# A change to a kernel

A Trainium2 kernel in Tile for eight cores. Each change is traced through the code before it is run; then its result is given, and at the end why.

## The inputs

From the reference program:

~~~python
D_MODEL = 1024
BATCH = 1
SEQ = 512
DEPTH = 1
DEC_BATCH = 1
DEC_SEQ = 1024
PAST_LEN = 128
D_MIX = D_MODEL
D_HYENA = D_MIX // 2
D_RET = D_MIX - D_HYENA
HYENA_ORDER = 2
N_RET_HEADS = 4
RET_HEAD_DIM = D_RET // N_RET_HEADS
RET_CHUNK = 128
D_FF = 2816
FILT_EMB = 33
FILT_BANDS = (FILT_EMB - 1) // 2
FILT_HIDDEN = 64
ROPE_BASE = 10000.0
NORM_EPS = 1e-6
HYENA_TARGET = 1e-2
FAST_DECAY_PCT = 0.3
SLOW_DECAY_PCT = 1.5
D_IN = (HYENA_ORDER + 1) * D_HYENA + 4 * D_RET
kernel_name = 'hybrid_hyena_retention_encoder'
~~~

The reference program's inputs, by name, type and shape, before any split over the cores:

~~~text
x_prompt: bfloat16 [1, 512, 1024]
x_sample: bfloat16 [1, 1024, 1024]
ffn1_pre_g: bfloat16 [1, 1024]
ffn1_w1: bfloat16 [1, 1024, 2816]
ffn1_w3: bfloat16 [1, 1024, 2816]
ffn1_w2: bfloat16 [1, 2816, 1024]
ffn1_post_g: bfloat16 [1, 1024]
mix_pre_g: bfloat16 [1, 1024]
w_in: bfloat16 [1, 1024, 3584]
short_w: bfloat16 [1, 3, 1536]
short_b: bfloat16 [1, 1536]
filt_w1: bfloat16 [1, 33, 64]
filt_b1: bfloat16 [1, 64]
filt_w2: bfloat16 [1, 64, 64]
filt_b2: bfloat16 [1, 64]
filt_w3: bfloat16 [1, 64, 64]
filt_b3: bfloat16 [1, 64]
filt_w4: bfloat16 [1, 64, 2048]
filt_freq: bfloat16 [1, 64]
hyena_bias: bfloat16 [1, 2, 512]
ret_log_decay_f: bfloat16 [1, 4]
ret_log_decay_b: bfloat16 [1, 4]
w_out: bfloat16 [1, 1024, 1024]
mix_post_g: bfloat16 [1, 1024]
ffn2_pre_g: bfloat16 [1, 1024]
ffn2_w1: bfloat16 [1, 1024, 2816]
ffn2_w3: bfloat16 [1, 1024, 2816]
ffn2_w2: bfloat16 [1, 2816, 1024]
ffn2_post_g: bfloat16 [1, 1024]
~~~

## The kernel

This version passes the check below. Parts that the changes do not touch are left out, as marked.

~~~python
import math
from contextlib import ExitStack
import ml_dtypes
import numpy as np
import concourse.bass as bass
import concourse.tile as tile
from concourse import mybir
from concourse.libnrt import ArmIdentity
from concourse.kernels.custom_comms.operand import get_peer_info
from concourse.kernels.custom_comms.mesh import (
    tile_mesh_allgather_device,
    tile_mesh_alltoall_device,
)
BF = mybir.dt.bfloat16
I32 = mybir.dt.int32
F32 = mybir.dt.float32
AF = mybir.ActivationFunctionType
OP = mybir.AluOpType
GROUPS = [list(range(8))]
EPS = 1e-6
D = 1024
FF = 2816
NFT = FF // 128
NT = 192
ALL8 = ("core_a", "core_b", "hbm")
MAGIC = 12582912.0
LNEXP = "natural_log_exp_and_others"
ACT = mybir.EngineType.Activation
def input_shard_spec():
    return {
        "x_prompt": (None, ALL8, None),
        "x_sample": (None, ALL8, None),
        "hyena_bias": (None, None, ALL8),
        "ret_log_decay_f": (None, ("core_a", "core_b")),
        "ret_log_decay_b": (None, ("core_a", "core_b")),
    }
def _bf(a):
    return np.ascontiguousarray(np.asarray(a, dtype=np.float32).astype(ml_dtypes.bfloat16))
def _f32(a):
    return np.ascontiguousarray(np.asarray(a, dtype=np.float32))
def _dft(L):
    H = L // 2
# ... lines 43 to 50 left out
    T = H // 128
    def pack(ms):
        a = np.stack(ms)
        return a.reshape(4, T, 128, H).transpose(2, 0, 1, 3).reshape(128, 4 * T * H)
    return pack([m[o] for o in order]), pack([m[o].T for o in order])
def _tables():
# ... lines 57 to 66 left out
    coef = np.zeros((128, 12, 3))
    for base, L in ((0, 1024), (8, 512)):
        ks = np.concatenate([np.arange(0, L, 2), np.arange(1, L, 2)]) + 0.5
# ... lines 70 to 78 left out
    for j in range(6):
        L = 1024 if j < 4 else 512
# ... lines 81 to 99 left out
    rot = np.zeros((8, 128, 2, 192))
# ... lines 101 to 113 left out
def kernel(tc, ins, outs):
    nc = tc.nc
    pid = nc.partition_id()
    PE, V, S, G, SP = nc.tensor, nc.vector, nc.scalar, nc.gpsimd, nc.sync
    tab = {k: nc.inline_tensor(v, name="tab_" + k) for k, v in _tables().items()}
    stack = ExitStack()
    order = tc.manual_schedule(engines={mybir.EngineType.SP})
    with order, stack, nc.allow_non_contiguous_dma(reason="small vectors"):
        P = stack.enter_context(tc.sbuf_pool(name="persist", bufs=1))
        W = stack.enter_context(tc.sbuf_pool(name="wts", bufs=8))
        N = stack.enter_context(tc.sbuf_pool(name="norm", bufs=2))
# ... lines 125 to 127 left out
        def mmt(shape, dt=F32):
            return psM.tile(shape, dt, name="mm", tag="m")
        def flt(shape, dt=F32):
            return psS.tile(shape, dt, name="fl", tag="s")
        def acct(shape):
            return psA.tile(shape, F32, name="acc", tag="a")
        def sst(shape=(128, NT)):
            return psS.tile(list(shape), F32, name="ss", tag="s")
        def wt(shape):
            return W.tile(shape, BF, name="w", tag="w")
        xs = P.tile([128, D], BF, name="xs", tag="xs")
        xp = P.tile([64, D], BF, name="xp", tag="xp")
        mats = P.tile([128, 768], BF, name="mats")
        ident, mean10, anti, swp, ones, mean7 = (mats[:, i * 128 : (i + 1) * 128] for i in range(6))
        A = stack.enter_context(tc.sbuf_pool(name="act", bufs=4))
        class Ffn:
            def __init__(self, nm, wt):
                self.wt = wt
                self.w1 = ins[nm + "_w1"][0].rearrange("(k p) f -> p k f", p=128)
                self.w3 = ins[nm + "_w3"][0].rearrange("(k p) f -> p k f", p=128)
                self.w2 = ins[nm + "_w2"][0].rearrange("(f p) d -> p f d", p=128)
                self.xg = self.rs = None
                self.Y = [acct([128, 2, NT]) for _ in range(4)]
                self.pend = []
                self.w = {}
                self.hook = lambda half: None
                self.mid = None
            def down(self):
                f, a, w2c, j = self.pend.pop(0)
                for dk in range(8):
                    PE.matmul(
                        self.Y[dk // 2][:, dk % 2, :],
                        w2c[:, j, dk * 128 : (dk + 1) * 128],
                        a[:],
                        start=(f == 0 and dk % 2 == 0),
                        stop=(f == NFT - 1),
                        skip_group_check=True,
                    )
            def load(self, c, part):
                if part == 0:
                    self.w[c] = [self.wt([128, 8, 256]), self.wt([128, 8, 256]), self.wt([128, 2, D])]
                if part < 2:
                    src = (self.w1, self.w3)[part][:, :, c * 256 : (c + 1) * 256]
                else:
                    src = self.w2[:, 2 * c : 2 * c + 2, :]
                SP.dma_start(out=self.w[c][part][:], in_=src)
            def chunk(self, c):
                if c not in self.w:
                    for part in range(3):
                        self.load(c, part)
                for j in range(2):
                    self.tile(c, j)
            def tile(self, c, j):
                w1c, w3c, w2c = self.w[c]
                ps = mmt([128, 2, NT])
                for i, w in enumerate((w1c, w3c)):
                    if i == 1 and self.mid:
                        self.mid()
                        self.mid = None
                    for k in range(8):
                        PE.matmul(ps[:, i, :], w[:, k, j * 128 : (j + 1) * 128], self.xg[:, k, :], start=(k == 0), stop=(k == 7))
                t1 = A.tile([128, NT], F32, name="t1", tag="t1")
                V.tensor_tensor(t1[:], ps[:, 0, :], self.rs[:], OP.mult)
                s = A.tile([128, NT], BF, name="s", tag="s")
                S.activation(s[:], t1[:], AF.Silu)
                a = A.tile([128, NT], BF, name="a", tag="a")
                V.tensor_tensor(a[:], ps[:, 1, :], s[:], OP.mult)
                self.pend.append((2 * c + j, a, w2c, j))
                self.hook(2 * (2 * c + j))
                if len(self.pend) > 2:
                    self.down()
                self.hook(2 * (2 * c + j) + 1)
            def finish(self, filler=None):
                preload(self.pend[-1][1])
                if filler:
                    while len(self.pend) > 1:
                        self.down()
                    filler()
                for dk in range(8):
                    for f, a, w2c, j in self.pend:
                        PE.matmul(
                            self.Y[dk // 2][:, dk % 2, :],
                            w2c[:, j, dk * 128 : (dk + 1) * 128],
                            a[:],
                            start=False,
                            stop=(f == NFT - 1),
                            skip_group_check=True,
                        )
        gst0 = P.tile([8, 128], BF, name="gst0")
        gst = P.tile([40, 128], BF, name="gst")
        gst2 = P.tile([16, 128], BF, name="gst2")
        brow = P.tile([128, 192], BF, name="brow")
        ctab = P.tile([128, 486], F32, name="ctab")
        rot = ctab[:, 0:384].rearrange("p (a b) -> p a b", a=2)
        coef, misc, sel = ctab[:, 384:420], ctab[:, 420:422], ctab[:, 422:486]
        lgt = P.tile([128, 2], BF, name="lgt")
        hbr = P.tile([1, 2, 64], BF, name="hbr")
        wst = ExitStack()
        W1 = wst.enter_context(tc.sbuf_pool(name="wts1", bufs=13))
        Q = wst.enter_context(tc.sbuf_pool(name="filt", bufs=1))
        win = Q.tile([128, 12, 64], F32, name="win")
        zf = Q.tile([66, 2, 768], BF, name="zf", tag="gp")
        fw1 = Q.tile([66, 128], BF, name="fw1")
        fw2 = Q.tile([128, 128], BF, name="fw2")
        fw3 = Q.tile([128, 128], BF, name="fw3")
        fw4 = Q.tile([128, 2, 256], BF, name="fw4")
        def wt1(shape):
            return W1.tile(shape, BF, name="w1", tag="w1")
        names = ["ffn1_pre_g", "ffn1_post_g", "mix_pre_g", "mix_post_g", "ffn2_pre_g", "ffn2_post_g"]
        S.dma_start(out=mats[:, 0:256], in_=tab["mats"][:, 0:256])
        SP.dma_start(out=xs[:], in_=ins["x_sample"][0])
        SP.dma_start(out=xp[:], in_=ins["x_prompt"][0])
        S.dma_start(out=gst0[:], in_=ins[names[0]][0].rearrange("(a b) -> a b", b=128))
        for i, n in enumerate(names[1:]):
            G.dma_start(out=gst[8 * i : 8 * i + 8, :], in_=ins[n][0].rearrange("(a b) -> a b", b=128))
        epsb = P.tile([128, 1], F32, name="epsb")
        one1 = P.tile([128, 1], F32, name="one1")
        dum = P.tile([128, 1], F32, name="dum")
# ... lines 246 to 251 left out
        wz = P.tile([128, 512], BF, name="wz", tag="sq")
# ... lines 253 to 258 left out
        def later(out, in_):
            tiny.append((out, in_))
# ... lines 261 to 275 left out
        later(ctab[:], tab["ctab"][bass.ds(pid, 1), :, :].rearrange("o p a -> (o p) a"))
        later(win[:], tab["win"][bass.ds(pid, 1), :, :].rearrange("o p (a b) -> (o p) a b", a=12))
        later(hbr[:], ins["hyena_bias"][:, :, :])
        for c in range(4):
            for part in range(3):
                ffn1.load(c, part)
                for _ in range(3):
                    if tiny and (c, part) > (1, 0):
                        o, i_ = tiny.pop(0)
                        SP.dma_start(out=o, in_=i_)
        for i in range(3):
            G.dma_start(out=gst2[3 * i : 3 + 3 * i, :], in_=sw[:, bass.ds((pid // 2) * 128 + 512 * i, 128)])
# ... lines 288 to 292 left out
        for i in range(3):
            G.dma_start(
                out=brow[:, i * 64 : i * 64 + 64], in_=sb[0:1, bass.ds(pid * 64 + 512 * i, 64)].broadcast_to([128, 64])
            )
        xT = P.tile([128, 8, NT], F32, name="xT")
        idf = P.tile([128, 128], F32, name="idf")
        onef = P.tile([128, 128], F32, name="onef")
        G.memset(onef[:], 1.0)
        G.tensor_copy(idf[:], ident)
        gT = P.tile([128, 72], F32, name="gT")
        gps = mmt([128, 8], BF)
        PE.transpose(gps[:], gst0[:], ident[0:8, 0:8])
        V.tensor_copy(gT[:, 0:8], gps[:])
        def rstd_row(out, x, floor):
            l = N.tile([128, NT], F32, name="ln", tag="ln")
            S.activation(l[:], x, AF.Ln, bias=floor)
            S.activation(out, l[:], AF.Exp, scale=-0.5)
        def preload(like):
            with tc.manual_schedule(engines={ACT}):
                S.copy(dum[0 : like.shape[0], :], like[:, 0:1])
                S.preload_act_table_set(LNEXP)
        def tok_sums(ss, sq, k):
            PE.matmul(ss[:], mean10, sq[:, k, :], start=(k == 0), stop=(k == 7))
        def rms(ss, tagn):
            rs = P.tile([128, NT], F32, name="rs" + tagn)
            es = P.tile([128, NT], F32, name="es" + tagn)
            rstd_row(rs[:], ss, epsb[:])
            V.tensor_scalar(es[:], ss, EPS, EPS, OP.add, OP.mult)
            return rs, es
        def keep_clock(w, n):
            ps = mmt([128, 512])
            for _ in range(n):
                PE.matmul(ps[:], w[:, 0, 0:128], w[:, 0, 0:512], start=True, stop=True)
        def first_norm():
            xg = P.tile([128, 8, NT], BF, name="xg1", tag="xg")
            sq = P.tile([128, 8, NT], BF, name="sq1", tag="sq")
            ss = sst()
            banks = []
            for b in range(2):
                ps = psA.tile([128, 4, NT], BF, name="tp", tag="a")
# ... lines 333 to 341 left out
            def rest():
                for k in range(8):
                    tok_sums(ss, sq, k)
                ffn1.rs, ffn1.es = rms(ss[:], "1")
                V.tensor_copy(xT[:, 0:4, :], banks[0][:])
                S.copy(xT[:, 4:8, :], banks[1][:])
            ffn1.xg, ffn1.mid = xg, rest
        def prenorm(x, gcol, tagn):
            xg = P.tile([128, 8, NT], BF, name="xg" + tagn, tag="xg")
            sq = P.tile([128, 8, NT], BF, name="sq" + tagn, tag="sq")
            ss = sst()
            for k in range(8):
# ... lines 354 to 356 left out
                else:
                    S.activation(sq[:, k, :], x[:, k, :], AF.Square)
                tok_sums(ss, sq, k)
            rs, es = rms(ss[:], tagn)
            return xg, rs, es
        def postnorm(Y, x, g, es, tagn):
            sq = P.tile([128, 8, NT], BF, name="sqp" + tagn, tag="sq")
            ss = sst()
            for b in range(4):
                o = sq[:, 2 * b : 2 * b + 2, :]
                S.activation(o, Y[b][:], AF.Square)
                for j in range(2):
                    k = 2 * b + j
                    tok_sums(ss, sq, k)
            sc = N.tile([128, NT], F32, name="sc", tag="sc")
            if es is not None:
                x2 = N.tile([128, NT], F32, name="x2", tag="x2")
                V.tensor_tensor(x2[:], ss[:], es, OP.add)
                rstd_row(sc[:], x2[:], 0.0)
            else:
                rstd_row(sc[:], ss[:], epsb[:])
            for k in range(8):
                t = N.tile([128, NT], F32, name="t", tag="t", bufs=3)
                V.scalar_tensor_tensor(t[:], Y[k // 2][:, k % 2, :], g[:, k : k + 1], sc[:], OP.mult, OP.mult)
                (V if k % 2 == 0 else G).tensor_tensor(x[:, k, :], x[:, k, :], t[:], OP.add)
        lg = P.tile([128, 2], F32, name="lg")
        g05 = P.tile([128, 16], F32, name="g05")
        frq = P.tile([128, 1], F32, name="frq")
        bfr = P.tile([128, 3], F32, name="bfr")
        dsc = P.tile([128, 9, 64], BF, name="dsc")
        TS = P.tile([128, 1920], BF, name="TS", tag="xs")
        TP = P.tile([64, 960], BF, name="TP", tag="xp")
        KT = P.tile([128, 2, 2, 12, 64], BF, name="KT")
        FW = P.tile([128, 10240], BF, name="FW")
        def fview(t, T):
            base, H = (0, 512) if T == 4 else (8192, 256)
            return t[:, base : base + 4 * T * H].rearrange("p (m t h) -> p m t h", m=4, t=T)
        sdg = [wt([128, 6, 256]) for _ in range(2)]
        def side():
# ... lines 396 to 410 left out
            for li, w in enumerate((fw1, fw2, fw3)):
                y = Q.tile([128, 768], F32, name="fy", tag="fy")
# ... lines 413 to 418 left out
                kk = Q.tile([128, 768], F32, name="fk", tag="fk")
                V.tensor_scalar(kk[:], y[:], MAGIC, MAGIC, OP.add, OP.subtract)
                V.tensor_tensor(y[:], y[:], kk[:], OP.subtract)
                two_pi = 2 * math.pi * (1 - 1e-6)
                hi = Q.tile([128, 768], BF, name="fhi", tag="fhi%d" % (li % 2))
                if li < 2:
                    S.activation(kk[:], y[:], AF.Sin, scale=two_pi)
                    lo = Q.tile([128, 768], BF, name="flo", tag="flo")
# ... lines 427 to 432 left out
            hw = Q.tile([128, 12, 4, 64], BF, name="hw", tag="hw")
            ab = Q.tile([128, 12, 256], BF, name="ab", tag="ab")
            for j in range(6):
                yield
                ps = flt([128, 2, 4, 64])
                PE.matmul(ps[:].rearrange("p a b c -> p (a b c)"), h3[:, j * 128 : (j + 1) * 128], fw4[:].rearrange("p a b -> p (a b)"), start=True, stop=True)
                for gr in range(2):
                    V.tensor_tensor(
                        hw[:, 2 * j + gr], ps[:, gr], win[:, 2 * j + gr, :].unsqueeze(1).broadcast_to([128, 4, 64]), OP.mult
                    )
                S.activation(ab[:, 2 * j : 2 * j + 2, :], hw[:, 2 * j : 2 * j + 2].rearrange("p a b c -> p a (b c)"), AF.Abs)
            halves = ((0, 8, 1.0 / 4096), (8, 12, 1.0 / 2048))
            dg = {}
            for (j0, j1, sc) in halves:
                yield
                ss = sst((128, 2))
                for u in range(2):
                    for j in range(j0, j1):
                        PE.matmul(
                            ss[:, u : u + 1],
                            ab[:, j, u * 128 : (u + 1) * 128],
                            ones[:, 0:1],
                            start=(u == 0 and j == j0),
                            stop=(j == j1 - 1),
                            skip_group_check=True,
                        )
                rn = Q.tile([128, 2], F32, name="rn", tag="rn")
                V.reciprocal(rn[:], ss[:])
                V.tensor_scalar(rn[:], rn[:], sc, None, OP.mult)
                dgr = dg[j0] = Q.tile([128, 256], F32, name="dgr", tag="dgr%d" % j0)
                for u in range(2):
                    V.tensor_scalar(dgr[:, u * 128 : (u + 1) * 128], idf[:], rn[:, u : u + 1], None, OP.mult)
            for (j0, j1, sc) in halves:
                yield
                rps = sst((128, 256))
                PE.matmul(rps[:], onef[:], dg[j0][:], start=True, stop=True)
                rnw = Q.tile([128, 256], F32, name="rnw", tag="rnw")
                S.copy(rnw[:], rps[:])
                for jj in range(j0, j1, 2):
                    hj = hw[:, jj : jj + 2].rearrange("p a b c -> p a (b c)")
                    (G if jj % 4 else V).tensor_tensor(hj, hj, rnw[:].unsqueeze(1).broadcast_to([128, 2, 256]), OP.mult)
                row = hw[0:1, j0].rearrange("p (o d) c -> p o d c", d=2)
                V.scalar_tensor_tensor(row[:, :, 0, :], hbr[:], sc, row[:, :, 0, :], OP.mult, OP.add)
                V.memset(row[:, :, 1, :], 0.0)
            yield
            gp = Q.tile([128, 12, 2, 2, 64], BF, name="gp", tag="gp")
            hv = hw[:].rearrange("p j (o d) c -> p j o d c", d=2)
            V.tensor_tensor(gp[:, :, 0], hv[:, :, :, 0, :], hv[:, :, :, 1, :], OP.add)
            V.tensor_tensor(gp[:, :, 1], hv[:, :, :, 0, :], hv[:, :, :, 1, :], OP.subtract)
            gv = gp[:].rearrange("p (j g) a o c -> p j g (a o c)", g=2)
            sd = sdg
            V.tensor_tensor(sd[0][:], gv[:, :, 0, :], gv[:, :, 1, :], OP.add)
            V.tensor_tensor(sd[1][:], gv[:, :, 0, :], gv[:, :, 1, :], OP.subtract)
        steps = side()
        when = (7, 9, 11, 16, 18, 22, 24, 28, 29, 30, 31, 32, 33, 34, 35, 36, 37, 38)
        ffn1.hook = lambda half: next(steps, None) if half in when else None
        with tc.manual_schedule(engines={mybir.EngineType.PE}):
            first_norm()
            for c in range(11):
# ... lines 492 to 494 left out
                if c == 6:
                    for i in range(5):
                        SP.dma_start(out=FW[:, i * 2048 : (i + 1) * 2048], in_=tab["dft_f"][:, i * 2048 : (i + 1) * 2048])
                for j in range(2):
                    ffn1.tile(c, j)
            assert next(steps, 0) == 0
        fsteps = [(T, j0, kt0, eo, kt) for (T, j0, kt0) in ((4, 0, 0), (2, 4, 8)) for eo in range(2) for kt in range(T)]
        fps = {}
        def spectrum(i):
            T, j0, kt0, eo, kt = fsteps[i]
            fv = fview(FW, T)
            ps = fps[i] = mmt([128, 2, 2, 128])
            for pm in range(2):
                for nt in range(T):
                    PE.matmul(
                        ps[:, pm].rearrange("p a b -> p (a b)"),
                        fv[:, 2 * pm + eo, nt, kt * 128 : (kt + 1) * 128],
                        sdg[(eo + pm) % 2][:, j0 + nt, :],
                        start=(nt == 0),
                        stop=(nt == T - 1),
                    )
        def twiddle(i):
            T, j0, kt0, eo, kt = fsteps[i]
            ps = fps.pop(i)
            ki = kt0 + eo * T + kt
            m = A.tile([128, 2, 192], F32, name="mk", tag="mk", bufs=2)
            mv = m[:].rearrange("p a b -> p (a b)")[:, 0:256]
            S.mul(mv, ps[:].rearrange("p a b c -> p (a b c)")[:, 128:384], coef[:, 3 * ki + 1 : 3 * ki + 2])
            for ri in range(2):
                V.scalar_tensor_tensor(
                    KT[:, ri, :, ki, :],
                    ps[:, ri, ri].rearrange("p (o c) -> p o c", o=2),
                    coef[:, 3 * ki + 2 * ri : 3 * ki + 2 * ri + 1],
                    mv[:, 128 - 128 * ri : 256 - 128 * ri].rearrange("p (o c) -> p o c", o=2),
                    OP.mult,
                    OP.add,
                )
        wst.close()
        mst = ExitStack()
        M = mst.enter_context(tc.sbuf_pool(name="mix", bufs=1, reuse_waits="tile"))
        IW = M.tile([128, 10240], BF, name="IW")
        win_ = ins["w_in"][0].rearrange("(k p) c -> p k c", p=128)
        sendH = M.tile([128, 8, 576], BF, name="sendH", tag="c1")
        recvH = M.tile([128, 8, 576], BF, name="recvH", tag="c2")
        xst = ExitStack()
        WX = xst.enter_context(tc.sbuf_pool(name="wtsx", bufs=6, reuse_waits="tile"))
        def win_cols(c0):
            if 1536 <= c0 < 1536 + 6 * 256:
                w = WX.tile([128, 8, 256], BF, name="wx", tag="wx")
            else:
                w = wt([128, 8, 256])
            SP.dma_start(out=w[:], in_=win_[:, :, c0 : c0 + 256])
            return w
        def proj(w, j):
            ps = acct([128, NT])
            for k in range(8):
                PE.matmul(ps[:], w[:, k, j * 128 : (j + 1) * 128], xg2[:, k, :], start=(k == 0), stop=(k == 7))
            return ps
        hw_ = [win_cols(c * 256) for c in range(6)]
        for i in range(5):
            SP.dma_start(out=IW[:, i * 2048 : (i + 1) * 2048], in_=tab["dft_i"][:, i * 2048 : (i + 1) * 2048])
        rw = [win_cols(1536 + c * 256) for c in range(8)]
        def decays():
            nlb = A.tile([128, 1], F32, name="nlb", tag="nlb", bufs=1)
            V.tensor_scalar(nlb[:], lg[:, 1:2], -1.0, None, OP.mult)
            iot = M.tile([128, 960], F32, name="iot", tag="rr")
            G.iota(iot[:], [[1, 960]], base=0, channel_multiplier=-1, allow_small_or_imprecise_dtypes=True)
            for (tl, np_, off, sh, col) in ((TS, 128, 896, 64, 0), (TP, 64, 448, 32, 1)):
                a0, a1 = off - sh, off + np_
                for c0 in range(0, tl.shape[1], 960):
                    io = iot[0:np_, :]
                    mb = A.tile([128, 3], F32, name="mb", tag="mb", bufs=3)
                    V.tensor_scalar(mb[:, 0:1], misc[:, col : col + 1], float(c0 - off), None, OP.add)
                    V.tensor_scalar(mb[:, 1:2], mb[:, 0:1], lg[:, 0:1], None, OP.mult)
                    V.tensor_scalar(mb[:, 2:3], mb[:, 0:1], nlb[:], None, OP.mult)
                    mb = mb[0:np_, :]
                    e0, e1 = min(max(a0 - c0, 0), 960), min(max(a1 - c0, 0), 960)
                    o = tl[:, c0 : c0 + 960]
                    if e0 > 0:
                        S.activation(o[:, 0:e0], io[:, 0:e0], AF.Exp, scale=nlb[0:np_, :], bias=mb[:, 2:3])
                    if e1 < 960:
                        S.activation(o[:, e1:960], io[:, e1:960], AF.Exp, scale=lg[0:np_, 0:1], bias=mb[:, 1:2])
                    if e1 > e0:
                        d = A.tile([128, 2, 192], F32, name="dd", tag="mk", bufs=2)
                        d1, d2 = d[0:np_, 0, 0 : e1 - e0], d[0:np_, 1, 0 : e1 - e0]
                        V.tensor_scalar(d1, io[:, e0:e1], mb[:, 0:1], 0.0, OP.add, OP.max)
                        V.tensor_scalar(d2, io[:, e0:e1], mb[:, 0:1], 0.0, OP.add, OP.min)
                        V.tensor_scalar(d2, d2, nlb[0:np_, :], None, OP.mult)
                        V.scalar_tensor_tensor(d1, d1, lg[0:np_, 0:1], d2, OP.mult, OP.add)
                        S.activation(o[:, e0:e1], d1, AF.Exp)
        with tc.manual_schedule(engines={mybir.EngineType.PE, mybir.EngineType.DVE, ACT}):
            ffn1.finish(lambda: spectrum(0))
            Y, g = ffn1.Y, g05[:, 0:8]
            xg2 = P.tile([128, 8, NT], BF, name="xg2", tag="xg")
            sqa = P.tile([128, 8, NT], BF, name="sqa", tag="sq")
            sqb = M.tile([128, 8, NT], BF, name="sqb", tag="c3")
            for b in range(4):
                S.activation(sqa[:, 2 * b : 2 * b + 2, :], Y[b][:], AF.Square)
            spectrum(1)
            twiddle(0)
            ss = sst()
            for k in range(8):
                tok_sums(ss, sqa, k)
            spectrum(2)
            x2 = N.tile([128, NT], F32, name="x2", tag="x2")
            sc = N.tile([128, NT], F32, name="sc", tag="sc")
            V.tensor_tensor(x2[:], ss[:], ffn1.es[:], OP.add)
            rstd_row(sc[:], x2[:], 0.0)
            twiddle(1)
            spectrum(3)
            twiddle(2)
            ss = sst()
            for p in range(4):
                for k in (2 * p, 2 * p + 1):
                    t = N.tile([128, NT], F32, name="t", tag="t", bufs=3)
                    V.scalar_tensor_tensor(t[:], Y[p][:, k % 2, :], g[:, k : k + 1], sc[:], OP.mult, OP.mult)
                    (V if k % 2 == 0 else G).tensor_tensor(xT[:, k, :], xT[:, k, :], t[:], OP.add)
                for k in (2 * p, 2 * p + 1):
                    S.activation(xg2[:, k, :], xT[:, k, :], AF.Copy, scale=gT[:, 16 + k : 17 + k])
                    if k % 2 == 0 and p < 3:
                        G.tensor_tensor(sqb[:, k, :], xT[:, k, :], xT[:, k, :], OP.mult)
                    else:
                        S.activation(sqb[:, k, :], xT[:, k, :], AF.Square)
                spectrum(4 + p)
                twiddle(3 + p)
                if p:
                    tok_sums(ss, sqb, 2 * p - 2)
                    tok_sums(ss, sqb, 2 * p - 1)
            spectrum(8)
            twiddle(7)
            tok_sums(ss, sqb, 6)
            tok_sums(ss, sqb, 7)
            rs2, es2 = rms(ss[:], "2")
            rs2b = rs2[:].unsqueeze(1).broadcast_to([128, 2, NT])
            for m in range(12):
                ps = proj(hw_[m // 2], m % 2)
                if m < 3:
                    spectrum(9 + m)
                if m < 4:
                    twiddle(8 + m)
                pr = m % 4
                V.tensor_tensor(
                    sendH[:, 2 * pr : 2 * pr + 2, (m // 4) * NT : (m // 4 + 1) * NT],
                    ps[:].unsqueeze(1).broadcast_to([128, 2, NT]),
                    rs2b,
                    OP.mult,
                )
                if m == 4:
                    rt = M.tile([128, 4, NT], F32, name="rt", tag="rt")
                    V.tensor_tensor(rt[:, 0], rot[:, 0], rs2[:], OP.mult)
                    V.tensor_tensor(rt[:, 1], rot[:, 1], rs2[:], OP.mult)
                    for i in range(2):
                        V.scalar_tensor_tensor(rt[:, 2 + i], rt[:, i], 128.0**-0.5, rs2[:], OP.mult, OP.mult)
                if m == 6:
                    decays()
        tile_mesh_alltoall_device(tc, recvH[:], sendH[:], replica_groups=GROUPS)
        sendR = M.tile([128, 8, 544], BF, name="sendR", tag="c3")
        recvR = M.tile([128, 8, 544], BF, name="recvR", tag="rr")
        G.memset(sendR[64:128, :, 416:544], 0.0)
        def rot_in(qk, h):
            ps = proj(rw[2 * qk + h // 2], h % 2)
            ab2 = A.tile([128, 2, NT], BF, name="rab", tag="rab", bufs=3)
            V.tensor_tensor(ab2[:], ps[:].unsqueeze(1).broadcast_to([128, 2, NT]), rt[:, 2 * qk : 2 * qk + 2], OP.mult)
            return ab2
        def rot_out(qk, h, ab2):
            ps2 = mmt([128, NT])
            PE.matmul(ps2[:], ident, ab2[:, 0], start=True, stop=False)
            PE.matmul(ps2[:], swp, ab2[:, 1], start=False, stop=True)
            if qk == 0:
                S.copy(sendR[:, 2 * h : 2 * h + 2, 0:64], ps2[:, 0:128].rearrange("p (a b) -> p a b", a=2))
                S.copy(sendR[:, 2 * h : 2 * h + 2, 64:96], ps2[:, 128:192].rearrange("p (a b) -> p a b", a=2))
            else:
                S.copy(sendR[:, 2 * h : 2 * h + 2, 96:288], ps2[:].unsqueeze(1).broadcast_to([128, 2, NT]))
        prev = None
        for qk in range(2):
# ... lines 670 to 674 left out
        rot_out(*prev)
        wv = rw[4:6]
        for (o, n, c0, np_) in ((0, 128, 288, 128), (128, 64, 416, 64)):
            ps = mmt([128, 512])
            for hh in range(2):
                for k in range(8):
                    PE.matmul(
                        ps[0:np_, hh * 256 : hh * 256 + 256], xg2[:, k, o : o + n], wv[hh][:, k, :], start=(k == 0), stop=(k == 7)
                    )
            for pr in range(2):
                S.copy(
                    sendR[0:np_].rearrange("p (h a) f -> p h a f", a=2)[:, :, pr, c0 : c0 + 128],
                    ps[0:np_, :].rearrange("p (h e) -> p h e", h=4),
                )
        tile_mesh_alltoall_device(tc, recvR[:], sendR[:], replica_groups=GROUPS)
        wo = []
        wout = ins["w_out"][0].rearrange("(k p) d -> p k d", p=128)
        gate = P.tile([1, 2], BF, name="gate")
        SP.dma_start(out=gate[:, 0:1], in_=recvH[0:1, 0, 0:1])
        for i in range(4):
            w = wt([128, 2, D])
            SP.dma_start(out=w[:], in_=wout[:, 2 * i : 2 * i + 2, :])
            wo.append(w)
        SP.dma_start(out=gate[:, 1:2], in_=recvR[0:1, 0, 0:1])
        xst.close()
        H = mst.enter_context(tc.sbuf_pool(name="hy", bufs=1, reuse_waits="tile"))
        uA = M.tile([128, 2, 3, 772], BF, name="uA", tag="c1")
        uS, uP = uA[:, :, :, 0:514], uA[:, :, :, 514:772]
        rv = recvH[:].rearrange("p r (i t) -> p r i t", i=3)
        for (t, Hf, o, n) in ((uS, 512, 0, 128), (uP, 256, 128, 64)):
            G.memset(t[:, :, :, 0:1], 0.0)
            G.tensor_copy(t[:, 0, :, Hf + 1], rv[:, 4, :, o])
            G.tensor_copy(t[:, 1, :, Hf + 1], rv[:, 3, :, o + n - 1])
            for i in range(3):
                V.tensor_copy(t[:, 0, i, 1 : Hf + 1].rearrange("p (r a) -> p r a", r=4), rv[:, 0:4, i, o : o + n])
                c = i * NT + o
                back = recvH[:, 7:3:-1, c + n - 1 : c - 1 : -1] if c > 0 else recvH[:, 7:3:-1, c + n - 1 :: -1]
                V.tensor_copy(t[:, 1, i, 1 : Hf + 1].rearrange("p (r a) -> p r a", r=4), back)
        Z = M.tile([128, 12, 192], BF, name="Z")
        sendY = M.tile([128, 8, NT], BF, name="sendY", tag="c3")
        recvY = M.tile([128, 8, NT], BF, name="recvY", tag="c2")
        sendO = {n: M.tile([128, 8, n], BF, name="sendO%d" % n) for n in (64, 32)}
        recvO = {n: M.tile([128, 8, n], BF, name="recvO%d" % n) for n in (64, 32)}
        def shortconv(T):
            u = uS if T == 4 else uP
            z0 = 0 if T == 4 else 8
            for ab_ in range(2):
                for i0 in range(0, T, 2):
                    ps = mmt([128, 2, 192])
                    for i in (i0, i0 + 1):
                        pv = ps[:, i - i0]
                        PE.matmul(pv, mean7, brow[:], start=(i == i0), stop=False, skip_group_check=True)
                        for s in range(3):
                            b = i * 128 + (s if ab_ == 0 else 2 - s)
                            for i3 in range(3):
                                PE.matmul(
# ... lines 731 to 734 left out
                                    stop=(s == 2),
                                    skip_group_check=True,
                                )
                    z = z0 + ab_ * T + i0
                    S.copy(Z[:, z : z + 2, :], ps[:])
                    yield
        def fold(T, a, b):
            sd = H.tile([128, 2, T, 64], BF, name="sd", tag="sdz%d" % T)
            V.tensor_tensor(sd[:, 0], a, b, OP.add)
            V.tensor_tensor(sd[:, 1], a, b, OP.subtract)
            return sd
        def hyena(T, sd):
            z0, kt0 = (0, 0) if T == 4 else (8, 8)
            fv, iv = fview(FW, T), fview(IW, T)
            psum = acct if T == 4 else flt
            for o in range(2):
                pk = []
                both = flt([128, 2, 2 * T, 64]) if T == 2 else None
                for pm in range(2):
                    ps = both[:, pm] if T == 2 else acct([128, 2 * T, 64])[:]
                    for eo in range(2):
                        for kt in range(T):
                            for nt in range(T):
                                PE.matmul(
                                    ps[:, eo * T + kt, :],
                                    fv[:, 2 * pm + eo, nt, kt * 128 : (kt + 1) * 128],
                                    sd[:, (eo + pm) % 2, nt, :],
                                    start=(nt == 0),
                                    stop=(nt == T - 1),
                                )
                    if T == 4:
                        b = H.tile([128, 2 * T, 64], BF, name="pm", tag="pm%d" % pm)
# ... lines 767 to 769 left out
                if T == 2:
                    b = H.tile([128, 2, 2 * T, 64], BF, name="pmb", tag="pmb")
                    S.copy(b[:], both[:])
                    pk = [b[:, 0], b[:, 1]]
                    yield
                kr, ki = KT[:, 0, o, kt0 : kt0 + 2 * T, :], KT[:, 1, o, kt0 : kt0 + 2 * T, :]
                t = H.tile([128, 4, 2 * T, 64], BF, name="tk", tag="tk%d" % T, bufs=1)
                y = H.tile([128, 2, 2 * T, 64], BF, name="yk", tag="yk%d" % T, bufs=1)
                V.tensor_tensor(t[:, 0], pk[0], kr, OP.mult)
                V.tensor_tensor(t[:, 3], pk[0], ki, OP.mult)
                if T == 4:
                    yield
                V.tensor_tensor(t[:, 1], pk[1], ki, OP.mult)
                V.tensor_tensor(y[:, 0], t[:, 0], t[:, 1], OP.add)
                V.tensor_tensor(t[:, 2], pk[1], kr, OP.mult)
                V.tensor_tensor(y[:, 1], t[:, 2], t[:, 3], OP.subtract)
                yield
                ps = psum([128, 2, T, 64])
                n = 0
                for pm in range(2):
                    for sa in range(2):
                        eo = (sa + pm) % 2
                        for nt in range(T):
                            for kt in range(T):
                                PE.matmul(
                                    ps[:, sa, nt, :],
                                    iv[:, 2 * pm + eo, kt, nt * 128 : (nt + 1) * 128],
                                    y[:, pm, eo * T + kt, :],
                                    start=(n == 0),
                                    stop=(pm == 1 and kt == T - 1),
                                    skip_group_check=True,
                                )
                                n += 1
                e = H.tile([128, T, 64], BF, name="ev", tag="ev%d" % T)
                S.copy(e[:], ps[:, 0])
                yield
                yy = H.tile([128, 2, T, 64], BF, name="yy", tag="yy%d" % T)
                V.tensor_tensor(yy[:, 0], ps[:, 1], e[:], OP.add)
                V.scalar_tensor_tensor(yy[:, 1], ps[:, 1], -1.0, e[:], OP.mult, OP.add)
                yv = yy[:].rearrange("p a t c -> p (a t) c")
                gate = Z[:, z0 : z0 + 2 * T, 64 * (o + 1) : 64 * (o + 2)]
                if o == 0:
                    zz = H.tile([128, 2 * T, 64], BF, name="zz", tag="zz%d" % T)
                    V.tensor_tensor(zz[:], yv, gate, OP.mult)
                    sd = fold(T, zz[:, 0:T], zz[:, T : 2 * T])
                else:
                    zz = H.tile([128, 2 * T, 2, 64], BF, name="zd", tag="zd%d" % T, bufs=1)
                    for u in range(2):
                        V.tensor_tensor(zz[:, :, u, :], yv, gate, OP.mult)
                yield
            if T == 2:
                both = flt([128, 2, 2, 128])
            for ab_ in range(2):
                ps = acct([128, 4, 128])[:] if T == 4 else both[:, ab_]
                for i in range(T):
                    PE.matmul(
                        ps[:, i if ab_ == 0 else T - 1 - i, :],
                        zz[:, ab_ * T + i].rearrange("p a b -> p (a b)"),
                        ident if ab_ == 0 else anti,
                        start=True,
                        stop=True,
                    )
                if T == 4:
# ... lines 833 to 836 left out
        class Ret:
            def __init__(self, T):
                big = T == 4
                self.n, self.kv = (64, 128) if big else (32, 64)
                self.q0, self.k0, self.v0 = (0, 96, 288) if big else (64, 224, 416)
                self.tab = TS if big else TP
                self.big = big
                self.sc, self.sm = {}, {}
                self.o = None
            def score(self, r):
                n, kv = self.n, self.kv
                ps = flt([kv, 8, n]) if not self.big and r % 2 else mmt([kv, 8, n])
                PE.matmul(ps[:], recvR[:, r, self.k0 : self.k0 + kv], recvR[:, :, self.q0 : self.q0 + n], start=True, stop=True)
                self.sc[r] = ps
            def mask(self, r, pool=False):
                n, kv = self.n, self.kv
                sm = H.tile([kv, 8, n], BF, name="sm", tag="sm%d" % n, bufs=4)
                c0 = (7 - r) * kv
                m = self.tab[:, c0 : c0 + 8 * kv].rearrange("p (a b) -> p a b", b=kv)[:, :, 0:n]
                src = self.sc.pop(r)
                eng = V
                if pool:
                    eng = G
                    b = H.tile([kv, 8, n], BF, name="sb", tag="sb%d" % n, bufs=2)
# ... lines 861 to 864 left out
            def out(self, r):
                if self.o is None:
                    self.o = mmt([128, 8 * self.n])
                PE.matmul(
                    self.o[:],
                    recvR[0 : self.kv, r, self.v0 : self.v0 + 128],
                    self.sm.pop(r)[:].rearrange("p a b -> p (a b)"),
                    start=(r == 0),
                    stop=(r == 7),
                )
            def square(self):
                n = self.n
                self.sq = H.tile([128, 8 * n], BF, name="rsq", tag="rsq%d" % n)
                S.activation(self.sq[:], self.o[:], AF.Square)
            def norm(self):
                n = self.n
                ss = flt([128, 8 * n])
                PE.matmul(ss[:], mean7, self.sq[:], start=True, stop=True)
                self.sd = rsd[:, 0:512] if self.big else rsd[:, 512:768]
                S.activation(self.sd, ss[:], AF.Ln, bias=epsb[:])
                S.activation(self.sd, self.sd, AF.Exp, scale=-0.5)
            def gate(self):
                n = self.n
                V.tensor_tensor(
                    sendO[n][:],
                    self.o[:].rearrange("p (a b) -> p a b", a=8),
                    self.sd.rearrange("p (a b) -> p a b", a=8),
                    OP.mult,
                )
        sil = H.tile([128, 4, NT], BF, name="sil")
        gps_ = {}
        def in_gate(h):
            gps_[h] = proj(rw[6 + h // 2], h % 2)
        def out_gate(h):
            ps = gps_.pop(h)
            t1 = A.tile([128, NT], F32, name="t1", tag="t1")
            V.tensor_tensor(t1[:], ps[:], rs2[:], OP.mult)
            S.activation(sil[:, h, :], t1[:], AF.Silu)
        rsd = M.tile([128, 768], F32, name="rsd", tag="rt")
        yR = M.tile([128, 4, NT], BF, name="yR")
        yT = M.tile([128, 4, NT], BF, name="yT")
        with tc.manual_schedule(engines={mybir.EngineType.PE, mybir.EngineType.DVE, ACT}):
            first = lambda T, z: fold(T, Z[:, z : z + T, 0:64], Z[:, z + T : z + 2 * T, 0:64])
            for _ in shortconv(4):
# ... lines 909 to 915 left out
            def start2():
                ch[2] = hyena(2, first(2, 8))
            def put_gate(h):
                out_gate(h)
            def send():
                tile_mesh_alltoall_device(tc, recvY[:], sendY[:], replica_groups=GROUPS)
            def take():
                for a in range(2):
                    V.tensor_copy(yT[64 * a : 64 * a + 64], recvY[64 * a : 64 * a + 64].rearrange("p (k a) f -> p k a f", a=2)[:, :, a, :])
            Y2 = []
            def w_out(k, dk, c0=0, c1=NT):
                if not Y2:
                    Y2.extend(acct([128, 2, NT]) for _ in range(4))
                y = yT[:, k, c0:c1] if k < 4 else yR[:, k - 4, c0:c1]
                PE.matmul(
                    Y2[dk // 2][:, dk % 2, c0:c1],
                    wo[k // 2][:, k % 2, dk * 128 : (dk + 1) * 128],
                    y,
                    start=(k == 0 and dk % 2 == 0),
                    stop=(k == 7),
                    skip_group_check=True,
                )
            def send_o(n):
                tile_mesh_alltoall_device(tc, recvO[n][:], sendO[n][:], replica_groups=GROUPS)
            def take_o(n):
                c0 = 0 if n == 64 else 128
                yv = yR[:, :, c0 : c0 + 2 * n].rearrange("p h (a b) -> p h a b", a=2)
                gv = sil[:, :, c0 : c0 + 2 * n].rearrange("p h (a b) -> p h a b", a=2)
                V.tensor_tensor(yv, recvO[n][:].rearrange("p (h a) f -> p h a f", a=2), gv, OP.mult)
            def w_ret(c0, c1):
                for dk in range(8):
                    for k in range(4, 8):
                        w_out(k, dk, c0, c1)
# ... lines 949 to 966 left out
        F = stack.enter_context(tc.sbuf_pool(name="fin", bufs=1, reuse_waits="tile"))
        with tc.manual_schedule(engines={mybir.EngineType.PE}):
# ... lines 969 to 973 left out
        xts = F.tile([128, D], F32, name="xts")
        xtp = F.tile([64, D], F32, name="xtp")
        est = F.tile([128, 2], F32, name="est")
# ... lines 977 to 994 left out
        sF = F.tile([128, D], BF, name="sF")
        pF = F.tile([64, D], BF, name="pF")
        oS = F.tile([128, 8, D], BF, name="oS")
        oP = F.tile([64, 8, D], BF, name="oP")
# ... lines 999 to 1002 left out
        gY = P.tile([128, 8, NT], BF, name="gY", tag="xg")
        sqf = P.tile([128, 8, NT], BF, name="sqf", tag="sq")
# ... lines 1005 to 1014 left out
        scf = F.tile([128, 2], F32, name="scf")
# ... lines 1016 to 1052 left out
        SP.dma_start(out=outs[0][0].rearrange("(r p) d -> p r d", p=64), in_=oP[:])
~~~

## The check

Each version is built for the chip and then run in the instruction-level simulator with its race detector on. The run must end, and the outputs must be finite and agree with the reference within bounds. A version can fail by a data race, a semaphore race, a deadlock, NaN or inf, wrong values, a read of memory that it has not written, or a refusal by the build. The simulator fills memory that was never written with NaN and refuses most reads of bytes that still belong to an earlier tile. Tile gives a tile its slot at its first write; tiles of one tag take their slots in the order in which the code first writes them, while other ready work may be reordered; a deadlock over slots is found when the kernel is built.

## Change 1, to the kernel above

~~~diff
--- before.py
+++ after.py
@@ -500,26 +500,31 @@
             assert next(steps, 0) == 0
         fsteps = [(T, j0, kt0, eo, kt) for (T, j0, kt0) in ((4, 0, 0), (2, 4, 8)) for eo in range(2) for kt in range(T)]
         fps = {}
-        def spectrum(i):
+        def spectrum(i, pms=(0, 1)):
             T, j0, kt0, eo, kt = fsteps[i]
             fv = fview(FW, T)
-            ps = fps[i] = mmt([128, 2, 2, 128])
-            for pm in range(2):
+            if pms[0] == 0:
+                fps[i] = mmt([128, 2, 2, 128])
+            for pm in pms:
                 for nt in range(T):
                     PE.matmul(
-                        ps[:, pm].rearrange("p a b -> p (a b)"),
+                        fps[i][:, pm].rearrange("p a b -> p (a b)"),
                         fv[:, 2 * pm + eo, nt, kt * 128 : (kt + 1) * 128],
                         sdg[(eo + pm) % 2][:, j0 + nt, :],
                         start=(nt == 0),
                         stop=(nt == T - 1),
                     )
-        def twiddle(i):
+        fmk = {}
+        def twiddle_a(i):
             T, j0, kt0, eo, kt = fsteps[i]
-            ps = fps.pop(i)
             ki = kt0 + eo * T + kt
             m = A.tile([128, 2, 192], F32, name="mk", tag="mk", bufs=2)
-            mv = m[:].rearrange("p a b -> p (a b)")[:, 0:256]
-            S.mul(mv, ps[:].rearrange("p a b c -> p (a b c)")[:, 128:384], coef[:, 3 * ki + 1 : 3 * ki + 2])
+            fmk[i] = m[:].rearrange("p a b -> p (a b)")[:, 0:256]
+            S.mul(fmk[i], fps[i][:].rearrange("p a b c -> p (a b c)")[:, 128:384], coef[:, 3 * ki + 1 : 3 * ki + 2])
+        def twiddle_b(i):
+            T, j0, kt0, eo, kt = fsteps[i]
+            ki = kt0 + eo * T + kt
+            ps, mv = fps.pop(i), fmk.pop(i)
             for ri in range(2):
                 V.scalar_tensor_tensor(
                     KT[:, ri, :, ki, :],
@@ -551,14 +556,13 @@
                 PE.matmul(ps[:], w[:, k, j * 128 : (j + 1) * 128], xg2[:, k, :], start=(k == 0), stop=(k == 7))
             return ps
         hw_ = [win_cols(c * 256) for c in range(6)]
-        for i in range(5):
-            SP.dma_start(out=IW[:, i * 2048 : (i + 1) * 2048], in_=tab["dft_i"][:, i * 2048 : (i + 1) * 2048])
-        rw = [win_cols(1536 + c * 256) for c in range(8)]
+        rw = [win_cols(1536 + c * 256) for c in range(6)]
+        rt = M.tile([128, 4, NT], F32, name="rt", tag="rt")
+        iot = M.tile([128, 960], F32, name="iot", tag="rr")
+        G.iota(iot[:], [[1, 960]], base=0, channel_multiplier=-1, allow_small_or_imprecise_dtypes=True)
         def decays():
             nlb = A.tile([128, 1], F32, name="nlb", tag="nlb", bufs=1)
             V.tensor_scalar(nlb[:], lg[:, 1:2], -1.0, None, OP.mult)
-            iot = M.tile([128, 960], F32, name="iot", tag="rr")
-            G.iota(iot[:], [[1, 960]], base=0, channel_multiplier=-1, allow_small_or_imprecise_dtypes=True)
             for (tl, np_, off, sh, col) in ((TS, 128, 896, 64, 0), (TP, 64, 448, 32, 1)):
                 a0, a1 = off - sh, off + np_
                 for c0 in range(0, tl.shape[1], 960):
@@ -582,72 +586,97 @@
                         V.tensor_scalar(d2, d2, nlb[0:np_, :], None, OP.mult)
                         V.scalar_tensor_tensor(d1, d1, lg[0:np_, 0:1], d2, OP.mult, OP.add)
                         S.activation(o[:, e0:e1], d1, AF.Exp)
-        with tc.manual_schedule(engines={mybir.EngineType.PE, mybir.EngineType.DVE, ACT}):
+        with tc.manual_schedule(engines={mybir.EngineType.PE, mybir.EngineType.DVE, mybir.EngineType.Pool, ACT}):
             ffn1.finish(lambda: spectrum(0))
             Y, g = ffn1.Y, g05[:, 0:8]
             xg2 = P.tile([128, 8, NT], BF, name="xg2", tag="xg")
             sqa = P.tile([128, 8, NT], BF, name="sqa", tag="sq")
             sqb = M.tile([128, 8, NT], BF, name="sqb", tag="c3")
+            twiddle_a(0)
             for b in range(4):
                 S.activation(sqa[:, 2 * b : 2 * b + 2, :], Y[b][:], AF.Square)
-            spectrum(1)
-            twiddle(0)
             ss = sst()
-            for k in range(8):
+            for k in range(6):
                 tok_sums(ss, sqa, k)
+            spectrum(1, (0,))
+            tok_sums(ss, sqa, 6)
+            tok_sums(ss, sqa, 7)
+            spectrum(1, (1,))
             spectrum(2)
+            twiddle_b(0)
             x2 = N.tile([128, NT], F32, name="x2", tag="x2")
             sc = N.tile([128, NT], F32, name="sc", tag="sc")
             V.tensor_tensor(x2[:], ss[:], ffn1.es[:], OP.add)
             rstd_row(sc[:], x2[:], 0.0)
-            twiddle(1)
             spectrum(3)
-            twiddle(2)
+            twiddle_a(1)
+            twiddle_a(2)
             ss = sst()
             for p in range(4):
                 for k in (2 * p, 2 * p + 1):
                     t = N.tile([128, NT], F32, name="t", tag="t", bufs=3)
                     V.scalar_tensor_tensor(t[:], Y[p][:, k % 2, :], g[:, k : k + 1], sc[:], OP.mult, OP.mult)
-                    (V if k % 2 == 0 else G).tensor_tensor(xT[:, k, :], xT[:, k, :], t[:], OP.add)
+                    (V if k % 2 == 0 or k == 7 else G).tensor_tensor(xT[:, k, :], xT[:, k, :], t[:], OP.add)
                 for k in (2 * p, 2 * p + 1):
+                    if k in (0, 2, 4):
+                        G.tensor_tensor(sqb[:, k, :], xT[:, k, :], xT[:, k, :], OP.mult)
                     S.activation(xg2[:, k, :], xT[:, k, :], AF.Copy, scale=gT[:, 16 + k : 17 + k])
-                    if k % 2 == 0 and p < 3:
-                        G.tensor_tensor(sqb[:, k, :], xT[:, k, :], xT[:, k, :], OP.mult)
-                    else:
+                    if k not in (0, 2, 4):
                         S.activation(sqb[:, k, :], xT[:, k, :], AF.Square)
-                spectrum(4 + p)
-                twiddle(3 + p)
-                if p:
-                    tok_sums(ss, sqb, 2 * p - 2)
-                    tok_sums(ss, sqb, 2 * p - 1)
-            spectrum(8)
-            twiddle(7)
+            hps = {}
+            def h_in(c, ks):
+                if c not in hps:
+                    hps[c] = acct([128, 2, NT])
+                for k in ks:
+                    for j in range(2):
+                        PE.matmul(
+                            hps[c][:, j], hw_[c][:, k, j * 128 : (j + 1) * 128], xg2[:, k, :],
+                            start=(k == 0 and j == 0), stop=(k == 7), skip_group_check=True,
+                        )
+            h_in(0, (0, 1))
+            for p in (1, 2, 3):
+                for c in range(p):
+                    h_in(c, (2 * p, 2 * p + 1))
+                tok_sums(ss, sqb, 2 * p - 2)
+                tok_sums(ss, sqb, 2 * p - 1)
+                if p < 3:
+                    h_in(p, range(2 * p + 2))
             tok_sums(ss, sqb, 6)
             tok_sums(ss, sqb, 7)
-            rs2, es2 = rms(ss[:], "2")
+            h_in(3, range(8))
+            rs2 = P.tile([128, NT], F32, name="rs2")
+            rstd_row(rs2[:], ss[:], epsb[:])
             rs2b = rs2[:].unsqueeze(1).broadcast_to([128, 2, NT])
-            for m in range(12):
-                ps = proj(hw_[m // 2], m % 2)
-                if m < 3:
-                    spectrum(9 + m)
-                if m < 4:
-                    twiddle(8 + m)
-                pr = m % 4
+            twiddle_b(1)
+            twiddle_b(2)
+            twiddle_a(3)
+            spectrum(4)
+            for c in range(6):
+                if c >= 4:
+                    h_in(c, range(8))
                 V.tensor_tensor(
-                    sendH[:, 2 * pr : 2 * pr + 2, (m // 4) * NT : (m // 4 + 1) * NT],
-                    ps[:].unsqueeze(1).broadcast_to([128, 2, NT]),
-                    rs2b,
+                    sendH[:, 4 * (c % 2) : 4 * (c % 2) + 4, (c // 2) * NT : (c // 2 + 1) * NT].rearrange("p (a b) n -> p a b n", a=2),
+                    hps[c][:].unsqueeze(2).broadcast_to([128, 2, 2, NT]),
+                    rs2b.unsqueeze(1).broadcast_to([128, 2, 2, NT]),
                     OP.mult,
                 )
-                if m == 4:
-                    rt = M.tile([128, 4, NT], F32, name="rt", tag="rt")
-                    V.tensor_tensor(rt[:, 0], rot[:, 0], rs2[:], OP.mult)
-                    V.tensor_tensor(rt[:, 1], rot[:, 1], rs2[:], OP.mult)
-                    for i in range(2):
-                        V.scalar_tensor_tensor(rt[:, 2 + i], rt[:, i], 128.0**-0.5, rs2[:], OP.mult, OP.mult)
-                if m == 6:
-                    decays()
+            twiddle_b(3)
+            V.tensor_tensor(rt[:, 0], rot[:, 0], rs2[:], OP.mult)
+            V.tensor_tensor(rt[:, 1], rot[:, 1], rs2[:], OP.mult)
+            for i in range(2):
+                V.scalar_tensor_tensor(rt[:, 2 + i], rt[:, i], 128.0**-0.5, rs2[:], OP.mult, OP.mult)
+            for i in range(4, 12):
+                if i > 4:
+                    spectrum(i)
+                twiddle_a(i)
+                twiddle_b(i)
+            decays()
         tile_mesh_alltoall_device(tc, recvH[:], sendH[:], replica_groups=GROUPS)
+        gate = P.tile([1, 2], BF, name="gate")
+        SP.dma_start(out=gate[:, 0:1], in_=recvH[0:1, 0, 0:1])
+        for i in range(5):
+            SP.dma_start(out=IW[:, i * 2048 : (i + 1) * 2048], in_=tab["dft_i"][:, i * 2048 : (i + 1) * 2048])
+        rw += [win_cols(1536 + c * 256) for c in (6, 7)]
         sendR = M.tile([128, 8, 544], BF, name="sendR", tag="c3")
         recvR = M.tile([128, 8, 544], BF, name="recvR", tag="rr")
         G.memset(sendR[64:128, :, 416:544], 0.0)
@@ -689,8 +718,6 @@
         tile_mesh_alltoall_device(tc, recvR[:], sendR[:], replica_groups=GROUPS)
         wo = []
         wout = ins["w_out"][0].rearrange("(k p) d -> p k d", p=128)
-        gate = P.tile([1, 2], BF, name="gate")
-        SP.dma_start(out=gate[:, 0:1], in_=recvH[0:1, 0, 0:1])
         for i in range(4):
             w = wt([128, 2, D])
             SP.dma_start(out=w[:], in_=wout[:, 2 * i : 2 * i + 2, :])
~~~

### Trace

**Step 1. The hunks, in order.**
- Hunk 1: `spectrum(i, pms=(0, 1))` allocates `fps[i]` (tag "m") only if `pms[0] == 0`. `twiddle` splits into `twiddle_a` (ACT, writes the "mk" tile, kept in `fmk`) and `twiddle_b` (DVE, writes `KT`).
- Hunk 2: the five `IW` loads and `rw` columns 6 and 7 leave this place. `rt` and `iot` are declared here, and `G.iota` moves ahead of the scheduled block.
- Hunk 3a: Pool joins the manual schedule. The order of spectra, twiddles, squares and sums changes.
- Hunk 3b: `proj` over `hw_` becomes `h_in` with `hps` tiles `[128, 2, NT]` (tag "a"). The `sendH` writes take four rows at a time, `rms(.., "2")` becomes `rstd_row`, and `decays()` moves last.
- Hunk 3c: after the first all-to-all come gate column 0, the `IW` loads and `rw += ...(6, 7)`.
- Hunk 4: the old gate allocation and gate column 0 read are removed.

**Step 2. Split spectrum.** Does `spectrum(1, (1,))` find its tile, and does its start destroy half 0? `spectrum(1, (0,))` sets `fps[1]`; the second call writes `fps[1][:, 1]`. With T=4 its nt=0 matmul carries start and clears the bank's written bits, but half 0 already received nt=3. The Trainium skill's PSUM page says that such a start clears bits and not data, so half 0 keeps its sums. The two `tok_sums` in between write another tile, hence another bank.

**Step 3. Split twiddle.** `twiddle_a(i)` reads flat columns 128:384 of `fps[i]` without popping. `twiddle_b(i)` pops both and reads `ps[:, 0, 0]` (0:128) and `ps[:, 1, 1]` (384:512), with `mv[:, 128:256]` and `mv[:, 0:128]`. These are the old slices. Calls to `_a` and `_b` each cover 0 to 11 once: 0, 1, 2, 3 explicitly, then `range(4, 12)`. `spectrum` covers 0 to 3, 4, then 5 to 11. Every `KT` column is written.

**Step 4. Slots of tag "m" and "mk".** The bufs of "m" is in a line left out. Can any count form a cycle? Suppose two slots. `spectrum(2)` on PE needs tile 0 released by `twiddle_b(0)`, which is first in DVE order and needs only `twiddle_a(0)`. `spectrum(3)` needs `twiddle_b(1)`, which sits on DVE after the whole p loop. The p loop's DVE work needs `sc`, which comes from the first `ss`, whose sums precede `spectrum(2)` on PE. It also needs Pool adds, which need only DVE results. `twiddle_a(1)` stands before the `xg2` copies on ACT and needs only `spectrum(1)`. So `twiddle_b(1)` is reachable while PE waits.

`spectrum(4)` then needs `twiddle_b(2)`, the next DVE work. `spectrum(5)` needs `twiddle_b(3)`, after `sendH` c=5, whose `h_in(5)` precedes `spectrum(5)` on PE. With one slot, `spectrum(2)` itself waits for `twiddle_b(1)`, by the same open path; three only loosen it.

"mk" has two slots. m(2) needs `twiddle_b(0)`; m(3) needs `twiddle_b(1)`, neither of which waits on the ACT instruction that needs the slot. From i=4 each pair closes in turn, and `dd` in `decays` comes after. No cycle appears.

**Step 5. Slots of tag "a".** The four `Y` tiles are live together, so at least four slots exist. `hps[0]` reuses one after the Square and the two DVE reads of `Y[0]`; `hps[1]` to `hps[3]` follow likewise. With exactly four, `hps[4]` waits for the DVE read of `hps[0]` in `sendH` c=0. That needs `rs2`, which needs `tok_sums(.., 6)` and `(.., 7)`, earlier on PE than `h_in(4)`. DVE's `twiddle_b(1)` and `(2)` before it need nothing later. The chain is open.

**Step 6. `h_in` accumulation.** c=0 gets k=0,1, then 2,3, 4,5, 6,7. c=1 gets 0..3 at p=1, then 4,5 and 6,7. c=2 gets 0..5 at p=2, then 6,7. c=3, 4, 5 get 0..7 at once. For every c, `start=(k == 0 and j == 0)` clears the bank once. The j=1, k=0 matmul then meets clear bits on its own columns and overwrites, and later ones add. No second start hits the bank. Size is 2*192*4 = 1536 bytes, within 2048.

**Step 7. `sendH` rows.** Formerly m=2c+j wrote rows 2*(m%4). For c=3, j=1: m=7, rows 6:8, block 1. Now rows 4*(3%2)=4 to 8 are viewed as a=2, b=2; a=j=1 gives rows 6:8, block 3//2=1. For c=0 the rows are 0:2 and 2:4, block 0; for c=5, 4:8, block 2. The match is exact. Operands: `hps` with a zero step in b, `rs2b` with zero steps in a and b, and one PSUM input. These are three free dimensions.

**Step 8. Norm sums.** First `ss`: k=0..5, then 6, 7, stop at 7. Second: 0,1 at p=1, 2,3 at p=2, 4,5 at p=3, then 6, 7. Is each `sqb[:, k]` written? Pool writes 0, 2, 4; ACT writes 1, 3, 5, 6, 7. The add for k=7 moves to DVE, the other odd ones stay on Pool; all are SBUF operands. `t` has three slots, each freed by its own add. `rs2` comes from the same `rstd_row` call. `es2` vanishes; no printed line reads it, and the mixer's projections are scaled by `rs2` (the values' factor rides on k, since `rt[:, 2 + i]` holds `rs2` twice), so they need no such correction. Lines 949 to 966 are left out.

**Step 9. `rt`, `iot`, tags.** `rt` is written on DVE after `rs2` and read by `rot_in` later; `rsd` follows in tag "rt". `iot` is written once by `G.iota`, read in `decays`, and `recvR` follows in "rr". The iota may wait for closed pools' tiles, whose last reads do not need later Pool work.

Now `decays()` comes after the last `sendH` write, so a peer may finish the first exchange while `iot` is still read here. Could that peer write `recvR` over it? Tile's collectives have ready signals for which peers wait, and this core's signal for `recvR` follows the release of `iot`. The exchange's body is not printed; the ordering rests on that signal. The Trainium skill does not say more.

**Step 10. SP order.** SP now issues `hw_`, `rw[0:6]`, gate column 0 after the exchange of `sendH`, `IW`, `rw[6:8]`, then `wo`. Does the first exchange need anything behind the gate? `sendH` needs `hw_`, `xg2` and `rs2`, none of them. `IW` is first read in `hyena`, which needs `recvH` through `uA` anyway. `rw[6]` is first read in `in_gate`; rotations and values use `rw[0:6]`. Tag "w" order stays `hw_`, `rw` 6 and 7, `wo`, and the freed slots belong to `sdg` and `hw_`, whose readers are all earlier on PE. `gate` is allocated before both of its reads. Nothing waits in a circle.

**Step 11. Forecast.** Addresses, accumulation flags and slot chains all close. Space does not grow. The riskiest new access is the peers' write of `recvR` over `iot` now that `decays()` runs last; the line that closes it is `recvR = M.tile(..., tag="rr")`, with the release tracked by tile and the collective's ready signal. The version is expected to pass.

Verdict before the run: it passes the check (chance of passing: 88 in 100).

### Result

The version passed the check.

## Why change 1 passed

A near version read memory that it had not written, or went out of bounds:

~~~text
concourse.bass_interp.WorkerFailure: Worker process crashed during simulation: 1 (exit code 1), 2 (exit code 1), 3 (exit code 1), 4 (exit code 1), 5 (exit code 1), 6 (exit code 1), 7 (exit code 1), 8 (exit code 1)
Worker 1 raised RuntimeError: Attempt to read data for sbuf tensor recvH_1182 (id: 167) accessed memory that's potentially conflicting with
- w1_594 (line 235, id: 99)
(The other workers' errors are in this exception's `raised`, and on stderr.)
~~~

From that version to this one:

~~~diff
--- before.py
+++ after.py
@@ -558,9 +558,4 @@
         hw_ = [win_cols(c * 256) for c in range(6)]
         rw = [win_cols(1536 + c * 256) for c in range(6)]
-        gate = P.tile([1, 2], BF, name="gate")
-        SP.dma_start(out=gate[:, 0:1], in_=recvH[0:1, 0, 0:1])
-        for i in range(5):
-            SP.dma_start(out=IW[:, i * 2048 : (i + 1) * 2048], in_=tab["dft_i"][:, i * 2048 : (i + 1) * 2048])
-        rw += [win_cols(1536 + c * 256) for c in (6, 7)]
         rt = M.tile([128, 4, NT], F32, name="rt", tag="rt")
         iot = M.tile([128, 960], F32, name="iot", tag="rr")
@@ -678,4 +673,9 @@
             decays()
         tile_mesh_alltoall_device(tc, recvH[:], sendH[:], replica_groups=GROUPS)
+        gate = P.tile([1, 2], BF, name="gate")
+        SP.dma_start(out=gate[:, 0:1], in_=recvH[0:1, 0, 0:1])
+        for i in range(5):
+            SP.dma_start(out=IW[:, i * 2048 : (i + 1) * 2048], in_=tab["dft_i"][:, i * 2048 : (i + 1) * 2048])
+        rw += [win_cols(1536 + c * 256) for c in (6, 7)]
         sendR = M.tile([128, 8, 544], BF, name="sendR", tag="c3")
         recvR = M.tile([128, 8, 544], BF, name="recvR", tag="rr")
~~~

The place most easily broken is the moved `SP.dma_start(out=gate[:, 0:1], in_=recvH[0:1, 0, 0:1])`. `recvH` is allocated early, in a pool opened after `wst.close()`, but the only printed write before this read is the exchange `tile_mesh_alltoall_device(tc, recvH[:], sendH[:], replica_groups=GROUPS)`. Change 1 keeps the gate DMA after that call, so the read is traced behind the write and depends on it. Of the reads of its receive buffer, the count that a collective declares holds only those that stand later in the code; a read that stands before the call does not wait for that count.

The near version put the gate DMA straight after the `rw` loads, before the exchange. Its message says a read of `recvH_1182` met bytes conflicting with `w1_594`, a tile of `W1.tile(shape, BF, name="w1", tag="w1")`, whose pool was closed before. The message names the pair but not the reading instruction. The reader is the gate DMA: it is the only `recvH` read among the lines that differ, and every other printed `recvH` read stands after the exchange in both versions. `IW` and the last two `rw` loads moved with it, but they read no `recvH`.

The deciding rule comes from the check: the simulator refuses most reads of bytes that still belong to an earlier tile, and a tile gets its slot at its first write. A `tile()` call writes nothing.

The other risks close too: each `hps` tile has one start, the `sendH` rows match the old ones, and every `twiddle_b` has its `twiddle_a` and `spectrum`.

On a chip. No chip run of this version is shown, and a pass in the simulator leaves that open.

The trace in hindsight. The forecast was right. Step 10 decided it by placing gate column 0 "after the exchange of `sendH`", but it asked only about waits, not about who writes `recvH` before that read.

Step 4 asks whether any count of slots can form a cycle, and its "No cycle appears" is false for one slot of "m". There `spectrum(2)` does get past its wait for `twiddle_b(1)`, as the step says, but `spectrum(4)` would wait for `twiddle_b(3)`, which follows `sendH` c=5, whose `h_in(5)` follows `spectrum(4)` on PE: a cycle. The two-slot trace holds.

Step 10 is also false in "both of its reads": the two printed DMAs write `gate`.

The slot counts of "m" and "a" are left out; the build settles that they suffice. Step 9's ready signal rested on an unprinted body; the simulated run found no race there.

To carry over. When a DMA that reads a collective's receive buffer is moved for queue order, check that it still stands after the call that writes the buffer, not merely after its `tile()` line.
